# A change to a kernel

A Trainium2 kernel in raw Bass. Each change is traced through the code before it is run; then its result is given, and at the end why.

## The inputs

From the reference program:

~~~python
D_MODEL = 1024
BATCH = 1
SEQ = 256
DEPTH = 1
MIX_WIDTH = D_MODEL
HEAD_DIM = 64
ATTN_WIDTH = MIX_WIDTH // 2
N_Q_HEADS = ATTN_WIDTH // HEAD_DIM
N_KV_HEADS = 2
KV_GROUP = N_Q_HEADS // N_KV_HEADS
KV_WIDTH = N_KV_HEADS * HEAD_DIM
WINDOW = 128
ATTN_BLOCK = 128
LRU_WIDTH = MIX_WIDTH - ATTN_WIDTH
LRU_BLOCKS = 8
LRU_BLOCK_W = LRU_WIDTH // LRU_BLOCKS
CONV_WIDTH = 4
LRU_C = 8.0
IN_SPLITS = [ATTN_WIDTH, ATTN_WIDTH + KV_WIDTH, ATTN_WIDTH + 2 * KV_WIDTH, ATTN_WIDTH + 2 * KV_WIDTH + LRU_WIDTH]
IN_COLS = ATTN_WIDTH + 2 * KV_WIDTH + 2 * LRU_WIDTH
N_EXPERTS = 32
TOP_K = 4
D_EXPERT = D_MODEL
SWIGLU_LIMIT = 7.0
SWIGLU_ALPHA = 1.702
MOE_BLOCK = 256
EPS = 1e-6
DEPTH_2 = 2
GRID_W = 64
ROPE_THETA = 10000.0
Q_BLOCK = 128
MLA_HEADS = 8
MLA_Q_LORA = 256
MLA_KV_LORA = 128
MLA_NOPE = 64
MLA_ROPE = 32
MLA_V = 64
MLA_QK = MLA_NOPE + MLA_ROPE
GQA_HEADS = 8
GQA_KV_HEADS = 2
GQA_HEAD_DIM = 64
POOL_WINDOWS = (2, 4, 8, 16)
POOL_GROUPS = 4
POOL_GROUP = 128
CONV_W = 3
def setup_inputs(seed=0):
    out = dict(first_inputs(seed))
    for name, value in second_inputs(seed + 1).items():
        if name != "x":
            out[name + "_2"] = value
    return out
def setup_inputs(seed=0):
    import zlib
    import numpy as np
    out = dict(_drawn_inputs(seed))
    spreads = {}
    factors = {'b_rg_a': 8.0,
     'b_rg_x': 8.0,
     'sinks': 8.0,
     'b_router': 3.63,
     'b_gu': 6.686,
     'b_down': 8.0,
     'mla_q_norm_g_2': 6.686,
     'mla_q_head_g_2': 7.095,
     'mla_k_head_g_2': 6.75,
     'gqa_q_head_g_2': 8.0,
     'gqa_k_head_g_2': 8.0,
     'ffn_conv_b_2': 5.591}
    for name, (base, spread) in spreads.items():
        noise = np.random.default_rng([zlib.crc32(name.encode()), seed]).standard_normal(out[name].shape)
        drawn = base * np.exp(spread * noise) if base else spread * noise
        out[name] = __import__('jax').numpy.asarray(drawn.astype(out[name].dtype))
    for name, factor in factors.items():
        out[name] = (out[name] * factor).astype(out[name].dtype)
    return out
~~~

## The kernel

This version passes the check below. Parts that the changes do not touch are left out, as marked.

~~~python
from contextlib import ExitStack
import numpy as np
import concourse.bass as bass
from concourse import mybir
F32 = mybir.dt.float32
F32R = mybir.dt.float32r
I32 = mybir.dt.int32
U32 = mybir.dt.uint32
ALU = mybir.AluOpType
ACT = mybir.ActivationFunctionType
AX = mybir.AxisListType
P = 128
# ... lines 13 to 33 left out
MRING = 16384
# ... lines 35 to 46 left out
    def __init__(self, sem, per=0):
        self.sem, self.per = sem, per
# ... lines 49 to 61 left out
class Fills:
    def __init__(self, order, nbanks, first=0):
        self.order = [(x[0], x[1], x[2] if len(x) > 2 else first + n % nbanks) for n, x in enumerate(order)]
        self.index = {name: n for n, (name, _, _) in enumerate(self.order)}
        self.count = {"act": 0, "dve": 0}
        self.drain, self.prior, last = [], [], {}
        for n, (_, who, bank) in enumerate(self.order):
# ... lines 69 to 79 left out
class Stream:
    def __init__(self, pieces, words, again=False):
# ... lines 82 to 84 left out
        for run in range(2 if again else 1):
            pos = 0
            for n, (name, w) in enumerate(pieces):
# ... lines 88 to 100 left out
class Arrivals:
    def __init__(self, signals, dmas):
        self.where, count = {}, [0] * len(signals)
        for n, (name, k) in enumerate(dmas):
# ... lines 105 to 107 left out
        for sig, c in zip(signals, count):
            sig.per = c
    def sem(self, name):
        return self.where[name][0].sem
    def here(self, name, run=None):
        sig, count = self.where[name]
        return sig.sem, sig.at(count, run)
def passes(rounds):
    marks = {1: ((0, 4),), 2: ((0, 2),), 3: ((0, 2), (2, 1)), 4: ((0, 1), (1, 1), (2, 1), (3, 1))}[rounds]
    return [(r, at, u, rounds in (2, 3) and r == rounds - 2) for r, (at, u) in enumerate(marks)]
def constants():
# ... lines 119 to 129 left out
    def rope(rot):
        rows = T // 64
        row = np.repeat(np.arange(rows, dtype=np.float32), 64)
        col = np.tile(np.arange(64, dtype=np.float32), rows)
        n = rot // 4
        inv = (np.float32(10000.0) ** (-np.arange(n, dtype=np.float32) / np.float32(n))).astype(np.float32)
        ang = np.concatenate([row[:, None] * inv, col[:, None] * inv], 1).astype(np.float32)
        return np.cos(ang).T, np.sin(ang).T
    def swap(n, base, half):
        m = np.zeros((P, P))
        for r in range(n):
            q = (r - base) % (2 * half) if r >= base else None
            partner = r if q is None else (r + half if q < half else r - half)
# ... lines 143 to 170 left out
    return at, off
def build(nc, dram, out, stop=None):
    ctx = ExitStack()
    CAT = dram["const_at"]
    V1, V1N = columns(VEC1)
    V2, V2N = columns(VEC2)
    CN = dram["consts"].shape[1]
    def sb(name, shape, dt=F32):
        return ctx.enter_context(nc.sbuf_tensor(name, shape, dt))
    def signal(name, per=0):
        return Signal(ctx.enter_context(nc.semaphore(name)), per)
    with ctx:
        xT = sb("xT", [P, DT, T])
        consts = sb("consts_sb", [P, CN])
        vec1 = sb("vec1", [P, V1N])
        vec2_all = sb("vec2_all", [P, NL, V2N])
        vec2 = sb("vec2", [P, V2N])
        counts_i = sb("counts_i", [1, NE + 1], I32)
        with nc.sbuf_tensor("ring", [P, RING], F32) as ring, nc.sbuf_tensor("heap", [P, HEAP], F32) as heap:
            pass
        sb("layer_ring", [P, LRING])
        h_hi, h_lo = sb("h_hi", [P, DT, T], F32R), sb("h_lo", [P, DT, T], F32R)
        w_hi, w_lo = sb("w_hi", [P, 2, UNIT], F32R), sb("w_lo", [P, 2, UNIT], F32R)
        f_hi, f_lo = sb("f_hi", [P, FT, T], F32R), sb("f_lo", [P, FT, T], F32R)
        sb("between", [P, 16384 - LRING])
        bias_pair = sb("bias_pair", [P, 2, 512], F32R)
        bias_sel = sb("bias_sel", [P, 2, FEW], F32R)
        psum = [ctx.enter_context(nc.psum_tensor(f"bank{b}", [P, 512], F32))[:, :] for b in range(8)]
        def const(name, n=None):
            o, w = CAT[name]
            return consts[:, o:o + (n or w)]
        def v1(name, i=None):
            o, w = V1[name]
            return vec1[:, o:o + w] if i is None else vec1[:, o + i:o + i + 1]
        def v2(name, i=None):
            o, w = V2[name]
            return vec2[:, o:o + w] if i is None else vec2[:, o + i:o + i + 1]
        class Carve:
            def __init__(self, spare=False):
                self.areas = [[heap, 0, HEAP]] + ([[ring, LRING + 2 * DT * T + 4 * UNIT, RING]] if spare else [])
            def __call__(self, *shape):
                n = int(np.prod(shape))
                for a in self.areas:
                    if a[1] + n <= a[2]:
                        ap = a[0][:, a[1]:a[1] + n]
                        a[1] += n
                        break
                else:
                    raise ValueError(f"no room for {shape}")
                if len(shape) == 2:
                    return ap.rearrange("p (a b) -> p a b", a=shape[0])
                if len(shape) == 3:
                    return ap.rearrange("p (a b c) -> p a b c", a=shape[0], b=shape[1])
                return ap
        ADA = 4 * 512
        ada_at = [[ADA * c for c in range(DT)]] + [[MRING + ADA * c for c in range(4)] + [ADA * c for c in range(4)]] * 2
        mix_at = {"w_xr": MRING, "w_xg": MRING + 4096, "w_kv": 0, "w_q": 3072, "wo_l": 8192, "wo_a": 12288}
        mix_cols = {"w_xr": 512, "w_xg": 512, "w_kv": 384, "w_q": 512, "wo_l": D, "wo_a": D}
        def ada(r, c):
            return ring[:, ada_at[r][c]:ada_at[r][c] + ADA]
        def mix_piece(name):
            n = mix_cols[name]
            k = 4 if name.startswith("wo") else DT
            return ring[:, mix_at[name]:mix_at[name] + k * n].rearrange("p (k n) -> p k n", k=k)
        EXPERT = [(f"gu{k}", 2 * D) for k in range(DT)] + [(f"dn{j}", 2 * D) for j in range(4)]
        exp_stream = Stream(EXPERT, RING)
        layer = [("w_lat", 8 * 416), ("w_gq0", 8 * 256), ("w_gq1", 8 * 256), ("w_po0", 8 * 256),
                 ("w_gkv", 8 * 384), ("w_po1", 8 * 256), ("ga0", 8 * 256), ("ga1", 8 * 256), ("w_uq", 2 * 768), ("w_ukv", 1024), ("ga2", 8 * 256),
                 ("pool_w", 4 * P)] + [(f"ga{n}", 8 * 256) for n in range(3, NG - NI)] \
            + [(f"br{b}{h}", 4 * 512) for h in range(2) for b in BR] + [(f"wo{i}", 8 * 256) for i in range(4)] \
            + [(f"up{j}", 8 * 2 * 256) for j in range(FT // 2)] \
            + [(f"down{j}{c}", min(DN_K, FT - DN_K * c) * 256) for j in range(4) for c in range(3)]
        lay_stream = Stream(layer, LRING, again=True)
        LAY_LAST = {"w_lat": "ckv", "w_gq0": "gq0", "w_gkv": "gk",
                    "w_uq": "uq3", "w_ukv": "uv1", "pool_w": "pl1", "up0": "up1"}
        def piece(stream, name, a, b=None):
            o = stream.at[name]
            ap = ring[:, o:o + stream.size[name]]
            return ap.rearrange("p (k n) -> p k n", k=a) if b is None else \
                ap.rearrange("p (k g n) -> p k g n", k=a, g=b)
# ... lines 251 to 257 stand in the diff
                           for n, _ in layer])
        out_stored = signal("out_stored")
        bias_sent, bias_in = signal("bias_sent"), signal("bias_in")
        bias_rows = nc.dram_tensor("bias_rows", (NE, 2 * D), F32, kind="Internal").ap()
        take = Carve()
        hT = take(DT, T)
        sq = take(DT, T)
        rstd = take(2, T)
        modT = take(48)
        scale1, scale2 = take(8), take(8)
        qT = take(4, T)
        kT = take(2, T)
        vtok = take(TT, P)
        xr = take(4, 3 + T)
        xg = take(4, T)
        xc = take(4, T)
        lru_a, lru_u = take(4, T), take(4, T)
        lru_t = take(4, T)
        decay, decay2 = take(4), take(4)
        small_done = take(1)
        mod_rows = take(512)
        w_rg = take(2 * 4, 64)
        small = take(64)
        probs = take(NH, 384)
        pT = take(2, 384)
        stat = take(8, 2, NH)
        attnT = take(4, T)
        w_route = take(DT, NE)
        assert take.areas[0][1] <= 19800, take.areas
        b_down = heap[0:NE, 19800:19800 + D]
        xn = sq
        merged = sq
        flat_probs = probs.rearrange("p a b -> p (a b)")
        lru_h = flat_probs[:, 1024:2048].rearrange("p (a b) -> p a b", a=4)
        gel = flat_probs[:, 2048:3072].rearrange("p (a b) -> p a b", a=4)
        sq_lru, sq_attn = lru_t, hT[:, 0:4, :]
        sq_x1 = heap[:, 7500:7500 + DT * T].rearrange("p (a b) -> p a b", a=DT)
        bias_cols = qT.rearrange("p a b -> p (a b)")[:, 0:512]
        bias_raw = lru_a.rearrange("p a b -> p (a b)").rearrange("p (a b) -> p a b", a=2)
        logits = attnT[0:NE, 0, :]
        first = [("ss1", "dve"), ("bg", "act"), ("ad0", "act"), ("at0", "dve"), ("xr0", "act"), ("xr1", "act"), ("xg0", "act"),
                 ("xg1", "act")] + [(f"rg{i}", "act") for i in range(4)] \
            + [("kd", "act"), ("v", "act"), ("q0", "act")] + [(f"s{h}", "dve") for h in range(4)] \
            + [("ssl", "dve"), ("q1", "act")] + [(f"s{h}", "dve") for h in range(4, NH)]
        MIXFILLS = Fills(first + [("pt0", "act", 0), ("pt1", "act", 1), ("o0", "act", 2), ("pt2", "act", 0), ("pt3", "act", 1),
                                  ("ad1", "act", 3), ("o1", "act", 2), ("pt4", "act", 0), ("pt5", "act", 1), ("at1", "dve", 3),
                                  ("o2", "act", 2), ("pt6", "act", 0), ("pt7", "act", 1), ("o3", "act", 2), ("ssa", "dve", 0),
                                  ("ad2", "act", 3), ("mo0", "dve", 4), ("mo1", "dve", 5), ("at2", "dve", 1), ("mo2", "dve", 6),
                                  ("mo3", "dve", 7), ("ss2", "dve", 0), ("lt", "act", 1), ("ht0", "act", 2), ("rt", "dve", 0),
                                  ("ht1", "act", 3), ("ht2", "act", 1), ("ht3", "act", 2), ("rank", "dve", 0),
                                  ("gT", "act", 3)], 8)
        mix_full = signal("mix_full")
        mix_drained = {"act": signal("mix_drained_act"), "dve": signal("mix_drained_dve")}
        ada_used = signal("ada_used")
        d_chain = signal("mixer_dve_chain")
        zeroed = signal("zeroed")
        sq_ready, var_ready, std_ready = signal("sq_ready"), signal("var_ready"), signal("std_ready")
        h_ready, h2_scaled = signal("h_ready"), signal("h2_scaled")
        negmax_ready, exp_ready = signal("negmax_ready"), signal("exp_ready")
        probs_ready = signal("probs_ready")
        conv_base, conv_ready = signal("conv_base"), signal("conv_ready")
        decay_ready = signal("decay_ready")
        a_ready, tanh_ready, sqrt_ready = signal("a_ready"), signal("tanh_ready"), signal("sqrt_ready")
        gel_poly, gel_tanh, lru_ready = signal("gel_poly"), signal("gel_tanh"), signal("lru_ready")
        lam_exp_in, lam_exp = signal("lam_exp_in"), signal("lam_exp")
        sqm_ready, merged_ready = signal("sqm_ready"), signal("merged_ready")
        top_ready, gate_exp = signal("top_ready"), signal("gate_exp")
        chosen_ready, gate_ready, slots_ready = signal("chosen_ready"), signal("gate_ready"), signal("slots_ready")
        h2T = hT
        htok = sq.rearrange("p a b -> p (a b)").rearrange("p (a b) -> p a b", a=TT)
        take_e = Carve()
        take_e.areas[0][1] = 2 * DT * T + 2 * T + 64
        x_tok = take_e(512)
        xgT = take_e(4, 2, FEW)
        act_g, act_u, act_s = take_e(512), take_e(512), take_e(512)
        hid, hidT, y_sb = take_e(512), take_e(512), take_e(512)
        sg_both = take_e(2 * T)
        sgT, sgC = sg_both[:, 0:T], sg_both[:, T:2 * T]
        xgC = take_e(4, 2, FEWER)
        act_gc, act_uc, act_sc, hid_c, hidT_c = take_e(T), take_e(T), take_e(T), take_e(T), take_e(T)
# ... lines 338 to 423 left out
        order += [(f"up{f}", "dve") for f in range(FT)] + [(f"dn{i}", "dve", b) for i, b in enumerate(DOWN_BANKS)]
        LF = Fills(order, 8)
        assert len({LF.bank(x) for x in ("dn0", "dn1", "dn2", "dn3", "up20", "up21")}) == 6
        assert LF.bank("ss1") != LF.bank("dn3") and LF.bank("cq") not in [LF.bank(f"dn{i}") for i in (1, 2, 3)]
        lay_full = signal("lay_full", len(order))
        lay_drained = {"act": signal("lay_drained_act", LF.count["act"]),
                       "dve": signal("lay_drained_dve", LF.count["dve"])}
        l_dchain = signal("layer_dve_chain", LCH["dve"])
        l_pchain = signal("layer_pool_chain", LCH["pool"])
        S = {name: signal(f"l_{name}", per) for name, per in {
            "vecs": 1, "sq1": 4, "var1": 1, "std1": 2, "xg": 2 * DT, "h1": 7, "lsq": 1, "lvar": 1, "lstd": 1, "lat": 1,
            "gsq": 1, "gvar": 1, "gstd": 1, "gn": 1, "rope_g": 1, "qvar": 1, "qstd": 1,
            "ksq": 1, "kvar": 2, "kstd": 1, "kn": 1, "rope_m": 3, "krope": 1, "mixed": 1,
            "nmax": 2 * NH, "fold": 2, "pnorm": 2 * NH, "merged": 4, "sq2": 4, "var2": 1, "std2": 1,
            "h2": 2, "vals": FT, "conv": FT, "silu": FT, "ffact": FT,
            "hfull": 2, "hhi": 16, "whi": NW + FT + 10, "wlo": NW + FT + 10, "wused": 8, "fhi": FT, "flo": FT}.items()}
        def unit(n):
            if n < FT:
                src = piece(lay_stream, f"up{n // 2}", 8, 2)[:, :, :, P * (n % 2):P * (n % 2 + 1)]
                name, src = f"up{n // 2}", src.rearrange("p k g n -> p (k g) n")
            else:
                i, c = divmod(n - FT, 3)
                name = f"down{i}{c}"
                src = piece(lay_stream, name, min(DN_K, FT - DN_K * c))
            shape = src.shape
            hi, lo = (x[:, n % 2, 0:shape[1] * shape[2]].rearrange("p (a b) -> p a b", a=shape[1]) for x in (w_hi, w_lo))
            before = n - 2
            if before < 2:
                free = (lay_full, LF.full("wo3"))
            elif before < FT:
                free = (lay_full, LF.full(f"up{before}"))
            else:
                i, c = divmod(before - FT, 3)
                free = (lay_full, LF.full(f"dn{i}")) if c == 2 else (S["wused"], 2 * i + c + 1)
            return name, src, hi, lo, free
        def early_unit(n):
            name, rows = (FIRST[n], DT) if n < NI else (f"ga{n - NI}", DT) if n < NG else (f"br{BR[(n - NG) % 3]}{(n - NG) // 3}", 4) if n < NG + NB else \
                (f"wo{n - NG - NB}", DT)
            hi, lo = (x[:, n % 2, :].rearrange("p (a b) -> p a b", a=rows) for x in (w_hi, w_lo))
            return name, piece(lay_stream, name, rows)[:, :, 0:hi.shape[2]], hi, lo
        def used(name):
            if name.startswith("down"):
                return S["wlo"], NW + FT + 3 * int(name[4]) + int(name[5]) - 1
            if name.startswith("up") and name != "up0":
                return S["wlo"], NW + 2 * int(name[2:])
            if name.startswith("ga"):
                return S["wlo"], NI + int(name[2:]) + 1
            if name in FIRST and name not in LAY_LAST:
                return S["wlo"], FIRST.index(name) + 1
            if name.startswith("br"):
                return S["wlo"], NG + 3 * int(name[3]) + BR.index(int(name[2])) + 1
            if name.startswith("wo"):
                return S["wlo"], NG + NB + int(name[2:]) + 1
            return lay_full, LF.full(LAY_LAST[name])
        def tiles_of(bank, w, x, first, parts):
            for a in range(2):
                last = nc.tensor.matmul(bank[0:parts, T * a:T * (a + 1)], w, x[0:parts, first + a, :],
                                        start=True, stop=True)
            return last
        def by_count(eng, e, expert):
            n = eng.value_load(counts_i[0:1, bass.ds(e, 1)], min_val=0, max_val=T)
            def among(classes):
                (most, rounds), rest = classes[0], classes[1:]
                if not rest:
                    expert(e, rounds)
                    return
                with eng.If(n <= most):
                    expert(e, rounds)
                with eng.Else():
                    among(rest)
            among(CLASSES)
        block = ctx.enter_context(nc.Block())
        @block.sync
        def _(sp):
            def last_of(name):
                sp.wait_ge(mix_full.sem, MIXFILLS.full(name))
            w_in = dram["w_in"].rearrange("(k p) n -> p k n", p=P)
            w_ada = dram["w_ada"].rearrange("(k p) n -> p k n", p=P)
            w_out = dram["w_out"].rearrange("(k p) n -> p k n", p=P)
            def load_ada(r, c):
                sp.dma_start(ada(r, c), w_ada[:, c, ADA * r:ADA * (r + 1)]).then_inc(ada_in[c].sem, 16)
            sp.dma_start(vec1[:, :], dram["vec1"]).then_inc(vec1_in.sem, 16)
            sp.dma_start(consts[:, 0:2 * P], dram["consts"][:, 0:2 * P]).then_inc(vec1_in.sem, 16)
# ... lines 507 to 514 stand in the diff
            sp.wait_ge(ada_used.sem, 2)
            dst = mix_piece("w_kv")
            for kv in range(2):
                for twice in range(2):
                    c = 128 * kv + 64 * twice
                    sp.dma_start(dst[:, :, c:c + 64], w_in[:, :, 512 + 64 * kv:576 + 64 * kv]).then_inc(mix_in["w_kv"].sem, 16)
            sp.dma_start(dst[:, :, 256:384], w_in[:, :, 640:768]).then_inc(mix_in["w_kv"].sem, 16)
            sp.wait_ge(ada_used.sem, 4)
            sp.dma_start(mix_piece("w_q"), w_in[:, :, 0:512]).then_inc(mix_in["w_q"].sem, 16)
            sp.dma_start(consts[:, 2 * P:], dram["consts"][:, 2 * P:]).then_inc(late_in.sem, 16)
            sp.wait_ge(mix_drained["act"].sem, MIXFILLS.drain[MIXFILLS.index["bg"]][1])
            sp.dma_start(bias_rows.rearrange("(j e) (b n) -> (e b) j n", e=8, n=P),
                         bias_cols.rearrange("p (j n) -> p j n", n=P)).then_inc(bias_sent.sem, 16)
            last_of("ad0")
            for name, k in (("wo_l", 4), ("wo_a", 0)):
                sp.dma_start(mix_piece(name), w_out[:, k:k + 4, :]).then_inc(mix_in[name].sem, 16)
            sp.dma_start(w_route, dram["w_router"].rearrange("(k p) n -> p k n", p=P)).then_inc(route_in.sem, 16)
            sp.dma_start(vec2_all[:, :, :], dram["vec2"]).then_inc(route_in.sem, 16)
            sp.dma_start(b_down, dram["b_down"]).then_inc(route_in.sem, 16)
            for c in range(DT):
                last_of("xr1" if c < 2 else "xg1" if c < 4 else "v" if c == 4 else "q1")
                load_ada(1, c)
            for c in range(DT):
                if c < DT - 1:
                    sp.wait_ge(ada_used.sem, DT - 1 + c + 1)
                else:
                    last_of("ad1")
                load_ada(2, c)
            sp.wait_ge(bias_sent.sem, 16)
            sp.wait_ge(merged_ready.sem, 1)
            for g in range(4):
                sp.dma_start(bias_raw[NE * g:NE * (g + 1)].rearrange("e g (c n) -> e (g c) n", n=P),
                             bias_rows.rearrange("e (b f n) -> f e b n", f=2, n=P)[g % 2]).then_inc(bias_in.sem, 16)
            def load_expert(e, free, names):
                gu = dram["w_gu"][e].rearrange("(k p) n -> p k n", p=P)
                dn = dram["w_down"][e].rearrange("(k p) n -> p k n", p=P)
                for name in names:
                    sp.wait_ge(*free(name))
                    j = int(name[2])
                    if name.startswith("gu"):
                        sp.dma_start(piece(exp_stream, name, 1)[:, 0, :], gu[:, j, :]).then_inc(exp_in[name].sem, 16)
                    else:
                        sp.dma_start(piece(exp_stream, name, 2), dn[:, 2 * j:2 * j + 2, :]).then_inc(exp_in[name].sem, 16)
            def after_mixer(name):
                lo = exp_stream.at[name]
                return mix_full.sem, MIXFILLS.full("mo3" if mix_at["wo_l"] <= lo < MRING else "ad2")
            def after_expert(e):
                def free(name):
                    j = int(name[2])
                    if name.startswith("gu"):
                        return (gu_used.sem, gu_used.at(j + 1, e)) if j < DT - 1 else (up_full.sem, up_full.at(R, e))
                    return (dn_used.sem, dn_used.at(j + 1, e)) if j < 3 else (y_full.sem, y_full.at(R, e))
                return free
            exp_names = [name for name, _ in EXPERT]
            load_expert(0, after_mixer, exp_names[0:4] + exp_names[8:12] + exp_names[4:8])
            with sp.Fori(0, NE - 1) as e:
                load_expert(e + 1, after_expert(e), exp_names)
            if stop == "moe":
                sp.wait_ge(xin_ready.sem, 8)
                sp.dma_start(out.rearrange("(k p) t -> p k t", p=P), xT[:, :, :]).then_inc(out_stored.sem, 16)
                sp.wait_ge(out_stored.sem, 16)
                return
            lay_names = [n for n, _ in layer]
            def load_layer(l, names, before):
                w_in2 = dram["w_in_2"][l].rearrange("(k p) n -> p k n", p=P)
                w_out2 = dram["w_out_2"][l].rearrange("(k p) n -> p k n", p=P)
                w_up = dram["ffn_w_up_2"][l].rearrange("(k p) (g n) -> p k g n", p=P, g=2)
                w_down = dram["ffn_w_down_2"][l].rearrange("(k p) n -> p k n", p=P)
                for name in names:
                    w = lay_stream.size[name]
                    if lay_stream.here(name):
                        for sig in (lay_full, S["wlo"]):
                            counts = [used(m)[1] for m in lay_stream.here(name) if used(m)[0] is sig]
                            if counts:
                                sp.wait_ge(sig.sem, sig.at(max(counts), l))
                    elif before is None:
                        j = (lay_stream.at[name] + w - 1) // exp_stream.size["gu0"]
                        if j < DT - 1:
                            sp.wait_ge(gu_used.sem, gu_used.at(j + 1, NE - 1))
                        else:
                            sp.wait_ge(up_full.sem, up_full.at(R, NE - 1))
                    else:
                        for sig in (lay_full, S["wlo"]):
                            counts = [used(lay_names[i])[1] for i in lay_stream.over[name] if used(lay_names[i])[0] is sig]
                            if counts:
                                sp.wait_ge(sig.sem, sig.at(max(counts), before))
# ... lines 601 to 626 left out
                    elif name.startswith("ga"):
                        n = int(name[2:])
                        c = 1696 + (n % 3) * D + 256 * (n // 3)
                        sp.dma_start(piece(lay_stream, name, 8), w_in2[:, :, c:c + 256]).then_inc(here, 16)
                    elif name.startswith("br"):
                        w_br = dram[("w_branch_mla_2", "w_branch_gqa_2", "w_branch_pool_2")[int(name[2])]][l]
                        c = 512 * int(name[3])
                        sp.dma_start(piece(lay_stream, name, 4), w_br.rearrange("(k p) n -> p k n", p=P)[:, :, c:c + 512]) \
                          .then_inc(here, 16)
                    elif name.startswith("wo"):
                        j = int(name[2])
                        sp.dma_start(piece(lay_stream, name, 8), w_out2[:, :, 256 * j:256 * (j + 1)]).then_inc(here, 16)
                    elif name.startswith("up"):
                        j = int(name[2:])
                        dst = piece(lay_stream, name, 8, 2)
                        for g in range(2):
                            sp.dma_start(dst[:, :, g, :], w_up[:, :, g, 256 * j:256 * (j + 1)]).then_inc(here, 16)
                    elif name.startswith("down"):
                        j, c = int(name[4]), int(name[5])
                        sp.dma_start(piece(lay_stream, name, min(DN_K, FT - DN_K * c)),
                                     w_down[:, DN_K * c:min(DN_K * (c + 1), FT), 256 * j:256 * (j + 1)]).then_inc(here, 16)
            early = [n for n in lay_names if not lay_stream.here(n)]
            late = [n for n in lay_names if lay_stream.here(n)]
            assert lay_names[:len(early)] == early
            load_layer(0, early, None)
            with sp.Fori(0, NL - 1) as l:
                load_layer(l, late, None)
                load_layer(l + 1, early, l)
            load_layer(NL - 1, late, None)
            for i in range(4):
                sp.wait_ge(lay_drained["dve"].sem, lay_drained["dve"].at(LF.drain[LF.index[f"dn{i}"]][1], NL - 1))
                sp.dma_start(out.rearrange("(k p) t -> p k t", p=P)[:, 2 * i:2 * i + 2, :], xT[:, 2 * i:2 * i + 2, :]) \
                  .then_inc(out_stored.sem, 16)
            sp.wait_ge(out_stored.sem, 64)
        @block.tensor
        def _(pe):
            mm = nc.tensor.matmul
            def product(outp, w, x, nk):
                for k in range(nk):
                    last = mm(outp, w(k), x(k), start=k == 0, stop=k == nk - 1)
                return last
            def opened(fills, drained, name, run=None):
                b = fills.before(name)
                if b:
                    pe.wait_ge(drained[b[0]].sem, drained[b[0]].at(b[1], run))
                return psum[fills.bank(name)]
            def halves(bank, parts=P):
                return bank[0:parts, :].rearrange("p (a b) -> p a b", a=2)
            ident = const("ident")
            def mix(name):
                return opened(MIXFILLS, mix_drained, name)
            def drained_mix(name):
                who, n = MIXFILLS.drain[MIXFILLS.index[name]]
                pe.wait_ge(mix_drained[who].sem, n)
            pe.wait_ge(vec1_in.sem, 32)
            pe.wait_ge(sq_ready.sem, 1)
            b = mix("ss1")
            product(b[:, 0:T], lambda k: const("ones"), lambda k: sq[:, k, :], DT).then_inc(mix_full.sem, 1)
            b = mix("bg")
            for j in range(4):
                last = nc.tensor.transpose(b[:, P * j:P * (j + 1)], v1("b_gu")[:, P * j:P * (j + 1)], ident)
            last.then_inc(mix_full.sem, 1)
            def modulate(r, chunks):
                b = mix(f"ad{r}") if 0 in chunks else psum[MIXFILLS.bank(f"ad{r}")]
                for k in chunks:
                    pe.wait_ge(ada_in[k].sem, 16 * (r + 1))
                    w = ada(r, k).rearrange("p (g n) -> p g n", g=4)
                    for g in range(4):
                        last = mm(b[32 * g:32 * g + 32, :], v1("c", k).to_broadcast([P, 32]), w[:, g, :],
                                  start=k == 0, stop=k == DT - 1)
                    if k < DT - 1:
                        last.then_inc(ada_used.sem, 1)
                    else:
                        last.then_inc(mix_full.sem, 1)
            def turn_modulation(r):
                drained_mix(f"ad{r}")
                b = mix(f"at{r}")
                for i in range(4):
                    last = nc.tensor.transpose(b[:, P * i:P * (i + 1)], mod_rows[:, P * i:P * (i + 1)], ident)
                last.then_inc(mix_full.sem, 1)
# ... lines 707 to 713 stand in the diff
                    if name == "v":
                        last = product(b[:, a, 0:P], lambda k: hT[:, k, P * a:P * (a + 1)],
                                       lambda k: w[:, k, 256:384], DT)
                    else:
                        c = (2 * i + a) * P
                        for k in range(DT):
                            if name == "xr0" and a == 0:
                                pe.wait_ge(h_ready.sem, k + 1)
                            last = mm(b[:, a, :], w[:, k, c:c + P], hT[:, k, :], start=k == 0, stop=k == DT - 1)
                last.then_inc(mix_full.sem, 1)
            def scores(heads):
                for h in heads:
                    b = mix(f"s{h}")
                    r = slice(HD * (h % 2), HD * (h % 2) + HD)
                    mm(b[:, 0:P], qT[r, h // 2, 0:P], kT[r, h // 4, 0:P], start=True, stop=True)
                    mm(b[:, P:3 * P], qT[r, h // 2, P:T], kT[r, h // 4, :], start=True, stop=True) \
                        .then_inc(mix_full.sem, 1)
            project("xr0", "w_xr", 0)
            project("xr1", "w_xr", 1)
            project("xg0", "w_xg", 0)
            project("xg1", "w_xg", 1)
            pe.wait_ge(rg_in.sem, 32)
            pe.wait_ge(conv_ready.sem, 1)
            for g in range(2):
                for i in range(2):
                    b = halves(mix(f"rg{2 * g + i}"))
                    for a in range(2):
                        t = 2 * i + a
                        for r in (slice(0, HD), slice(HD, P)):
                            last = mm(b[r, a, :], w_rg[r, 4 * g + t, :], xc[r, t, :], start=True, stop=True)
                    last.then_inc(mix_full.sem, 1)
            project("kd", "w_kv", 0)
            project("v", "w_kv", 1)
            project("q0", "w_q", 0)
            drained_mix("q0")
            scores(range(4))
            pe.wait_ge(sqm_ready.sem, 1)
            product(mix("ssl")[:, 0:T], lambda k: const("ones"), lambda k: sq_lru[:, k, :], 4).then_inc(mix_full.sem, 1)
            project("q1", "w_q", 1)
            drained_mix("q1")
            scores(range(4, NH))
            def out_product(i, half):
                b = halves(mix(f"mo{i}")) if half == "l" else halves(psum[MIXFILLS.bank(f"mo{i}")])
                w = mix_piece(f"wo_{half}")
                for a in range(2):
                    for k in range(4):
                        c = (2 * i + a) * P
                        last = mm(b[:, a, :], w[:, k, c:c + P], merged[:, (4 if half == "l" else 0) + k, :],
                                  start=half == "l" and a == 0 and k == 0, stop=half == "a" and k == 3,
                                  skip_group_check=True)
                return last
            def turn_probs(heads):
                for h in heads:
                    b = mix(f"pt{h}")
                    for i in range(3):
                        last = nc.tensor.transpose(b[:, P * i:P * (i + 1)], probs[:, h, P * i:P * (i + 1)], ident)
                    last.then_inc(mix_full.sem, 1)
            def weigh(pair):
                b = mix(f"o{pair}")
                for g in (2 * pair, 2 * pair + 1):
                    drained_mix(f"pt{g}")
                    r = slice(HD * (g % 2), HD * (g % 2) + HD)
                    kv = slice(HD * (g // 4), HD * (g // 4) + HD)
                    pt = pT[:, g % 2, :]
                    mm(b[r, 0:P], vtok[:, 0, kv], pt[:, 0:P], start=True, stop=True)
                    mm(b[r, P:T], vtok[:, 0, kv], pt[:, P:2 * P], start=True, stop=False)
                    last = mm(b[r, P:T], vtok[:, 1, kv], pt[:, 2 * P:3 * P], start=False, stop=True)
                last.then_inc(mix_full.sem, 1)
            pe.wait_ge(merged_ready.sem, 1)
            pe.wait_ge(mix_in["wo_l"].sem, 16)
            out_product(0, "l")
            out_product(1, "l")
            pe.wait_ge(probs_ready.sem, 1)
            turn_probs((0, 1))
            modulate(1, range(4))
            weigh(0)
            turn_probs((2, 3))
            modulate(1, range(4, DT))
            weigh(1)
            pe.wait_ge(probs_ready.sem, 2)
# ... lines 794 to 805 left out
            pe.wait_ge(mix_in["wo_a"].sem, 16)
# ... lines 807 to 872 left out
            def turn_hidden(bank, x, blocks):
                for i, n in enumerate(blocks):
# ... lines 875 to 1065 left out
            for l in range(NL):
                def lay(name):
                    return opened(LF, lay_drained, name, l)
                def arrived(name):
# ... lines 1070 to 1076 left out
                def squares(name, ones, x, groups, parts=P):
                    b = halves(lay(name), parts)
                    for a, (o, nk) in enumerate(groups):
                        last = product(b[:, a, :], lambda k: ones, lambda k: x[0:parts, o + k, :], nk)
                    last.then_inc(lay_full.sem, 1)
                def done(sig, n=1):
                    pe.wait_ge(S[sig].sem, S[sig].at(n, l))
# ... lines 1084 to 1112 left out
                arrived("w_lat")
# ... lines 1114 to 1133 left out
                arrived("w_gq0")
# ... lines 1135 to 1137 left out
                arrived("w_gkv")
# ... lines 1139 to 1163 left out
                arrived("w_uq")
# ... lines 1165 to 1167 left out
                arrived("w_ukv")
# ... lines 1169 to 1190 left out
                arrived("pool_w")
# ... lines 1192 to 1282 left out
                arrived("up0")
# ... lines 1284 to 1333 left out
        def _(act):
# ... lines 1335 to 1364 left out
            for g, dst in enumerate((lru_a, lru_u)):
# ... lines 1366 to 1393 left out
            def exponents(half):
                hs = slice(4 * half, 4 * half + 4)
                act.wait_ge(negmax_ready.sem, half + 1)
                f(stat[:, 3, :, hs], stat[:, 3, :, hs], ACT.Exp)
                for h in range(4 * half, 4 * half + 4):
                    for blk, (c0, c1) in enumerate(((0, P), (P, 3 * P))):
# ... lines 1400 to 1499 left out
            for l in range(NL):
# ... lines 1501 to 1509 left out
                def ready(sig, n=1):
                    act.wait_ge(S[sig].sem, S[sig].at(n, l))
# ... lines 1512 to 1658 left out
        def _(dve):
# ... lines 1660 to 1746 left out
            def masked(half):
                hs = slice(4 * half, 4 * half + 4)
                for h in range(4 * half, 4 * half + 4):
# ... lines 1750 to 1752 left out
                own(f"s{4 * half + 3}")
# ... lines 1754 to 1759 left out
            def normalized(half):
                hs = slice(4 * half, 4 * half + 4)
                dve.wait_ge(exp_ready.sem, half + 1)
# ... lines 1763 to 1855 left out
            def select_bias(e):
                for f in range(2):
                    for half in (slice(0, 2 * NE), slice(2 * NE, P)):
                        ins = v.tensor_copy(bias_sel[half, f, :], const("ident", 2 * P)[half, bass.ds(e + NE * f + half.start, 1)]
# ... lines 1860 to 1953 left out
            for l in range(NL):
# ... lines 1955 to 1964 left out
                def ready(sig, n=1):
                    dve.wait_ge(S[sig].sem, S[sig].at(n, l))
# ... lines 1967 to 2130 left out
                for h in range(2):
                    for j, br in enumerate(BR):
# ... lines 2133 to 2231 left out
        def _(pool):
# ... lines 2233 to 2236 left out
            for l in range(NL):
# ... lines 2238 to 2240 left out
                def fold(sig):
                    q = L["sq"]
                    for i in (1, 2):
                        pool.wait_ge(S[sig].sem, S[sig].at(i + 1, l))
# ... lines 2245 to 2259 left out
                for i, w in enumerate(POOLS):
# ... lines 2261 to 2282 left out
def kernel(**inputs):
# ... lines 2284 to 2317 left out
    for name in ("w_ada", "w_in", "w_rg_a", "w_rg_x", "w_out", "w_router", "w_gu", "w_down", "b_down"):
# ... lines 2319 to 2324 left out
    for name, a in sent.items():
        arrays[f"in_{name}"] = np.ascontiguousarray(a)
        dram[name] = nc.dram_tensor(f"in_{name}", a.shape, F32, kind="ExternalInput").ap()
# ... lines 2328 to 2331 left out
~~~

## The check

Each version is built for the chip and then run in the instruction-level simulator with its race detector on. The run must end, and the outputs must be finite and agree with the reference within bounds. A version can fail by a data race, a semaphore race, a deadlock, NaN or inf, wrong values, a read of memory that it has not written, or a refusal by the build. The simulator fills memory that was never written with NaN and refuses most reads of bytes that still belong to an earlier tile. The race detector takes semaphore waits and drains, with what follows from them, as order. Queue order serves between TensorE's matmuls and transposes, except in the row-tile case below; on another engine it does not order a compute instruction's write after an earlier compute instruction's read, whatever the distance. It also counts as data races, when nothing orders them, two engines on one PSUM bank and 32-partition quadrant, reads included; two matmuls from different row tiles of one tiling mode into one bank and quadrant; and two Pool instructions in which different Q7 cores both read or both write the same 16 partitions, the cores being counted from each operand's start partition. A wait on an engine's compute instruction covers its earlier compute instructions. Most reads of SBUF or PSUM bytes last written under another tensor's name are refused, padding included.

## Change 1, to the kernel above

~~~diff
--- before.py
+++ after.py
@@ -251,7 +251,7 @@
         x_in, vec1_in, late_in = signal("x_in"), signal("vec1_in"), signal("late_in")
         rg_in, route_in = signal("rg_in"), signal("route_in")
         ada_in = [signal(f"ada_in{c}") for c in range(DT)]
-        mix_in = {name: signal(f"in_{name}") for name in mix_at}
+        mix_in = {name: signal(f"in_{name}") for name in (*mix_at, "w_xr1")}
         exp_in = {n: signal(f"in_{n}", 16) for n, _ in EXPERT}
         lay_in = Arrivals([signal(f"lay_in{i}") for i in range(11)],
                           [(n, {"w_gkv": 5}.get(n, 2 if n[:2] == "up" else 1))
@@ -507,8 +507,10 @@
             sp.dma_start(xT[:, :, :], dram["xT"].rearrange("(k p) t -> p k t", p=P)).then_inc(x_in.sem, 16)
             for c in range(DT):
                 load_ada(0, c)
-            for name, col in (("w_xr", 768), ("w_xg", 1280)):
-                sp.dma_start(mix_piece(name), w_in[:, :, col:col + 512]).then_inc(mix_in[name].sem, 16)
+            for half, sig in enumerate(("w_xr", "w_xr1")):
+                sp.dma_start(mix_piece("w_xr")[:, :, 256 * half:256 * half + 256],
+                             w_in[:, :, 768 + 256 * half:1024 + 256 * half]).then_inc(mix_in[sig].sem, 16)
+            sp.dma_start(mix_piece("w_xg"), w_in[:, :, 1280:1792]).then_inc(mix_in["w_xg"].sem, 16)
             for g, w in enumerate(("w_rg_a", "w_rg_x")):
                 sp.dma_start(w_rg[:, 4 * g:4 * g + 4, :],
                              dram[w].rearrange("(t b) i j -> (b i) t j", b=2)).then_inc(rg_in.sem, 16)
@@ -707,7 +709,8 @@
             modulate(0, range(DT))
             turn_modulation(0)
             def project(name, w_name, i):
-                pe.wait_ge(mix_in[w_name].sem, 16 * (5 if w_name == "w_kv" else 1))
+                arrived = "w_xr1" if name == "xr1" else w_name
+                pe.wait_ge(mix_in[arrived].sem, 16 * (5 if w_name == "w_kv" else 1))
                 w = mix_piece(w_name)
                 b = halves(mix(name))
                 for a in range(2):
~~~

### Trace

1. Hunks in order.
 - `mix_in` gains the key `"w_xr1"`, one more semaphore named `in_w_xr1`.
 - On the sync queue, one DMA of `w_in[:, :, 768:1280]` into `mix_piece("w_xr")` becomes two: columns 0:256 signalling `mix_in["w_xr"]`, columns 256:512 signalling `mix_in["w_xr1"]`. The `w_xg` DMA is written out alone.
 - In `project`, the wait uses `mix_in["w_xr1"]` when `name == "xr1"`, otherwise `mix_in[w_name]`.

2. Source and destination indices. `mix_piece("w_xr")` is ring[:, 16384:20480] viewed as [128, 8, 512]. Half 0: destination columns 0:256, source 768:1024. Half 1: destination 256:512, source `768 + 256` = 1024 to `1024 + 256` = 1280. Together they cover the old range 768:1280, each destination column from the same source column. `w_xg` source 1280:1792 equals `col:col + 512` at col 1280. Shapes are [128, 8, 256] on both sides. The last dim is contiguous, in 1 KiB runs. Values are unchanged.

3. Descriptor limits. Each half has 128 partitions x 8 runs = 1024 runs, over 16 engines 64 each, far below 65,535. Dim 0 steps partitions; later dims stay in the row. Legal.

4. Which columns does each projection read? `c = (2 * i + a) * P`. For xr0, i=0: c = 0, 128, so columns 0:256, exactly half 0. For xr1, i=1: c = 256, 384, so columns 256:512, exactly half 1. xr0 waits `mix_in["w_xr"]` >= 16, one DMA's full increment. xr1 waits `mix_in["w_xr1"]` >= 16, likewise one DMA. Neither semaphore has two DMAs in flight, so no partial-fill confusion arises.

5. Name handling inside `project`. Calls are xr0, xr1, xg0, xg1, kd, v, q0, q1. `arrived` is a local string in `project`. A later `def arrived(name)` stands in the tensor function, inside `for l in range(NL)`. Does the local shadow anything used here? Assignment in `project` makes `arrived` local to `project`, and it is assigned before its use. The outer function is untouched. The `w_kv` count of 5 still matches: 2 x 2 + 1 = 5 DMAs, 80. For `w_xg`, `w_q` the count is 16 with one DMA each.

6. Who else uses `mix_in` or iterates over it? Printed uses: `mix_in["w_kv"]`, `mix_in["w_q"]`, `mix_in[name]` for wo_l and wo_a, and the waits on wo_l, wo_a. `mix_at` and `mix_cols` do not gain the key, and `mix_piece` is never called with "w_xr1" (the halves use "w_xr" on the sync side and `w_name` in `project`), so no KeyError.

7. Semaphore name and count. `signal(f"in_{name}")` gives "in_w_xr1". Names of `exp_in` are in_gu*, in_dn*; no clash. Does one more semaphore exceed 256? Printed ones: about 5 single inputs, ada 8, mix 7 with the new one, exp 12, lay 11, out and bias 3, mixer about 35, layer signals about 45 in `S` plus 5. That is near 130; the expert section's declarations are left out, but the printed expert names (gu_used, up_full, dn_used, y_full, xin_ready) suggest tens at most. Runtime-reserved counts are not stated in the Trainium skill. A total under 256 is likely.

8. Reuse of the ring region. Does anything overwrite the xr region before half 1 has landed and been read? `load_ada(1, c)` writes at MRING + 2048*c for c=0..3: c<2 covers 16384:20480, guarded by `last_of("xr1")`. xr1's `mix_full` increment follows its last matmul. PE completes in order, so xr0's reads are finished too. xr1 waited on half 1's DMA. Half 0 landed before xr0 started, and xr0 precedes xr1 on the same queue. Thus the write after read and the write after DMA write are both ordered: half 0 DMA → PE xr0 wait → xr1 completion → sync wait. c = 2, 3 wait for xg1 and cover 20480:24576, the w_xg area, with its DMA waited by xg0.

9. Was the region free at the time of the initial writes? Ada round 0 occupies 0:16384 (8 x 2048), disjoint from 16384 upward. These are first writes; `ring` and `heap` are closed tensors whose space the following `sb` names may overlay. `h_hi` and the rest are later users; the two halves write the same bytes under the same name `ring` as the old DMA, and each byte that xr0 or xr1 reads is written under it before.

10. The two halves in flight together: destinations interleave per row but share no byte (0:256 against 256:512 of each 512). No overlap for a detector working by bytes. If it compared bounding ranges, half 1's landing could be set against xr0's reads; the passing code already lands interleaved column slices of `w_kv` in flight together, though no reader overlaps there. Apart from the PSUM bank and Pool cases, the check describes accesses to the same memory, so these disjoint elements do not conflict.

11. Hang check. The sync queue does not wait between these DMAs; every awaited count is met exactly. `h_ready` waits in xr0 and bank openings are unchanged. xr1 starting later or earlier does not alter any other ordering: xg0 waits its own semaphore.

12. Weighing: no fault follows. The riskiest new access is xr0's read of `w[:, k, 0:256]` while the second half is still landing; `c = (2 * i + a) * P` with i=0 keeps it inside half 0, and the xr1 wait on `mix_in["w_xr1"]` covers the rest and the later `load_ada(1, c)` overwrite. The forecast is a pass, with small remaining risk from the semaphore total and the detector's granularity.

Verdict before the run: it passes the check (chance of passing: 95 in 100).

### Result

The version passed the check. It also gave the right result on a Trainium2 chip.

## Why change 1 passed

A near version failed with a semaphore race:

~~~text
SemaphoreRace: PE (I-588) waits for semaphore $113 in_w_xr >= 16, which can be met by SP (I-63) (incremented it to 16) and also by SP (I-64) (incremented it to 32): on hardware the wait may pass after either.
~~~

From that version to this one:

~~~diff
--- before.py
+++ after.py
@@ -252,5 +252,5 @@
         rg_in, route_in = signal("rg_in"), signal("route_in")
         ada_in = [signal(f"ada_in{c}") for c in range(DT)]
-        mix_in = {name: signal(f"in_{name}") for name in mix_at}
+        mix_in = {name: signal(f"in_{name}") for name in (*mix_at, "w_xr1")}
         exp_in = {n: signal(f"in_{n}", 16) for n, _ in EXPERT}
         lay_in = Arrivals([signal(f"lay_in{i}") for i in range(11)],
@@ -508,8 +508,8 @@
             for c in range(DT):
                 load_ada(0, c)
-            for name, col in (("w_xr", 768), ("w_xr", 1024), ("w_xg", 1280)):
-                n = 256 if name == "w_xr" else 512
-                o = col - 768 if name == "w_xr" else 0
-                sp.dma_start(mix_piece(name)[:, :, o:o + n], w_in[:, :, col:col + n]).then_inc(mix_in[name].sem, 16)
+            for half, sig in enumerate(("w_xr", "w_xr1")):
+                sp.dma_start(mix_piece("w_xr")[:, :, 256 * half:256 * half + 256],
+                             w_in[:, :, 768 + 256 * half:1024 + 256 * half]).then_inc(mix_in[sig].sem, 16)
+            sp.dma_start(mix_piece("w_xg"), w_in[:, :, 1280:1792]).then_inc(mix_in["w_xg"].sem, 16)
             for g, w in enumerate(("w_rg_a", "w_rg_x")):
                 sp.dma_start(w_rg[:, 4 * g:4 * g + 4, :],
@@ -710,5 +710,6 @@
             turn_modulation(0)
             def project(name, w_name, i):
-                pe.wait_ge(mix_in[w_name].sem, 16 * (5 if w_name == "w_kv" else i + 1 if w_name == "w_xr" else 1))
+                arrived = "w_xr1" if name == "xr1" else w_name
+                pe.wait_ge(mix_in[arrived].sem, 16 * (5 if w_name == "w_kv" else 1))
                 w = mix_piece(w_name)
                 b = halves(mix(name))
~~~

The delicate place is the wait before `project("xr0", "w_xr", 0)`. The load of `w_xr` is now two DMAs with no wait between them, and xr0 should start once the first has landed.

In the near version both DMAs added 16 to `mix_in["w_xr"]`, and xr0 waited for `16 * (i + 1)` = 16. The message names this: the wait on `in_w_xr >= 16` can be met by SP (I-63) or by SP (I-64). The DMA page gives the reason: a DMA's 16 is made of separate engine completions, so the second DMA's early ones can fill the count before the first has fully landed. xr0 could then read stale columns 0:256.

This version sends the halves to `w_xr` and `w_xr1`. Each semaphore receives one DMA, so 16 has one meaning. `arrived = "w_xr1" if name == "xr1" else w_name` picks the right one. `c = (2 * i + a) * P` gives columns 0 and 128 for xr0, 256 and 384 for xr1, so each reads only its own half. The overwrite by `load_ada(1, c)` for c = 0, 1 still waits for `last_of("xr1")`, which follows both halves.

The trace in hindsight. The forecast was right. Step 4 decided it: each semaphore has one DMA, and each projection reads only its half. Steps 2 and 8 close the indices and the reuse of the ring. Step 7 rested on left-out expert declarations and a guess; the printed signals sum to 126, so "near 130" stands. The message numbers `in_w_xr`, the fourteenth signal declared in the printed code, as $113, so about 100 numbers likely precede the kernel's own and the room is tighter than 256 suggests; the pass settles that it fits. The pass also settles step 10's doubt: interleaved columns raised no data race.

To carry over. When one DMA is split so that a consumer can start on the first part, check that no two of the parts in flight share a semaphore whose intermediate value is awaited, and that each consumer's columns lie inside the part that it waits for.
